# A change to a kernel

A Trainium2 kernel in raw Bass for eight cores. Each change is traced through the code before it is run; then its result is given, and at the end why.

## The inputs

From the reference program:

~~~python
D_MODEL = 1024
BATCH = 2
SEQ = 8192
DEPTH = 1
GRID_W = 64
HEAD_DIM = 64
A_Q_HEADS = 8
A_KV_HEADS = 2
A_GROUP = A_Q_HEADS // A_KV_HEADS
A_WIDTH = A_Q_HEADS * HEAD_DIM
B_HEADS = 4
B_V_DIM = 2 * HEAD_DIM
B_WIDTH = B_HEADS * B_V_DIM
ROPE_THETA = 10000.0
AXIAL_THETA = 10000.0
Q_BLOCK = 128
NORM_EPS = 1e-6
D_FF = -(-8 * D_MODEL // (3 * 256)) * 256
SPLIT_SIZES = (
    A_Q_HEADS * HEAD_DIM,
    A_KV_HEADS * HEAD_DIM,
    A_KV_HEADS * HEAD_DIM,
    B_HEADS * 2 * HEAD_DIM,
    B_HEADS * 2 * HEAD_DIM,
    B_HEADS * B_V_DIM,
    D_MODEL,
    D_MODEL,
)
IN_WIDTH = sum(SPLIT_SIZES)
def setup_inputs(seed: int = 0) -> dict:
    key = jax.random.key(seed)
    ks = jax.random.split(key, 20)
    def nrm(k, shape, scale):
        return jax.random.normal(k, shape, jnp.float32) * scale
    def gain(k, shape):
        return 1.0 + 0.02 * jax.random.normal(k, shape, jnp.float32)
    return {
        "x": nrm(ks[0], (BATCH, SEQ, D_MODEL), 1.0),
        "norm_mix": gain(ks[1], (DEPTH, D_MODEL)),
        "w_in": nrm(ks[2], (DEPTH, D_MODEL, IN_WIDTH), D_MODEL ** -0.5),
        "q_norm_a": gain(ks[3], (DEPTH, HEAD_DIM)),
        "k_norm_a": gain(ks[4], (DEPTH, HEAD_DIM)),
        "lambda_q1": nrm(ks[5], (DEPTH, HEAD_DIM), 0.1),
        "lambda_k1": nrm(ks[6], (DEPTH, HEAD_DIM), 0.1),
        "lambda_q2": nrm(ks[7], (DEPTH, HEAD_DIM), 0.1),
        "lambda_k2": nrm(ks[8], (DEPTH, HEAD_DIM), 0.1),
        "subln_b": gain(ks[9], (DEPTH, B_V_DIM)),
        "w_proj_a": nrm(ks[10], (DEPTH, A_WIDTH, D_MODEL), A_WIDTH ** -0.5),
        "w_proj_b": nrm(ks[11], (DEPTH, B_WIDTH, D_MODEL), B_WIDTH ** -0.5),
        "w_out": nrm(ks[12], (DEPTH, D_MODEL, D_MODEL), D_MODEL ** -0.5),
        "norm_ffn": gain(ks[13], (DEPTH, D_MODEL)),
        "w_gate_ffn": nrm(ks[14], (DEPTH, D_MODEL, D_FF), D_MODEL ** -0.5),
        "w_up_ffn": nrm(ks[15], (DEPTH, D_MODEL, D_FF), D_MODEL ** -0.5),
        "w_down_ffn": nrm(ks[16], (DEPTH, D_FF, D_MODEL), D_FF ** -0.5),
        "norm_final": gain(ks[17], (D_MODEL,)),
    }
~~~

## The kernel

This version passes the check below. Parts that the changes do not touch are left out, as marked.

~~~python
import math
from collections import namedtuple
from contextlib import ExitStack
import numpy as np
import concourse.bass as bass
import concourse.mybir as mybir
from concourse.bass_utils import run_bass_kernel_spmd
F32 = mybir.dt.float32
BF16 = mybir.dt.bfloat16
AF = mybir.ActivationFunctionType
ALU = mybir.AluOpType
AX = mybir.AxisListType
S = 8192
D = 1024
# ... lines 15 to 18 left out
NVEC = 3 * 1024 + 2 * 64 + 256
# ... lines 20 to 29 left out
def bc_mid(ap2d, h):
    (ps, pn), (s, n) = ap2d.ap
    return bass.AP(ap2d.tensor, ap2d.offset, [[ps, pn], [0, h], [s, n]])
def bc_last(ap2d, n):
    (ps, pn), (s, h) = ap2d.ap
    return bass.AP(ap2d.tensor, ap2d.offset, [[ps, pn], [s, h], [0, n]])
def bc_heads(ap3d, h):
    (ps, pn), (s0, n0), (s1, n1) = ap3d.ap
    return bass.AP(ap3d.tensor, ap3d.offset, [[ps, pn], [s0, n0], [0, h], [s1, n1]])
def heads(ap, h):
    return ap.rearrange("p (h d) -> p h d", h=h)
def wview(w, p=128):
    return w.ap().rearrange("(c p) n -> p c n", p=p)
# ... lines 43 to 45 left out
    def put(self, name, shape, dt):
        n = 4 if dt == F32 else 2
        for k in shape[1:]:
            n *= k
        t = self.nc.alloc_sbuf_tensor_at(name, shape, dt, offset=self.off)
        self.off += (n + 63) // 64 * 64
        assert self.off <= SBUF_END, (name, self.off)
        return t
    def many(self, k, name, shape, dt):
        return [self.put(f"{name}{i}", shape, dt) for i in range(k)]
def Sems(nc, es, prefix, names):
    return namedtuple("Sems", names)(*[es.enter_context(nc.semaphore(prefix + n)) for n in names.split()])
def build_program():
    nc = bass.Bass("TRN2", target_bir_lowering=False)
    def din(name, shape, dt=F32):
        return nc.dram_tensor(name, shape, dt, kind="ExternalInput")
    x_all = din("x_all", [S, D])
    tab_all = din("tab_all", [S, 256])
    w_kva = din("w_kva", [D, 256])
    w_kvb = din("w_kvb", [D, 1024])
    w_q = din("w_q", [D, 1024])
    w_g = din("w_g", [D, 2048])
    w_pa = din("w_pa", [512, D])
    w_pb = din("w_pb", [512, D])
    w_out = din("w_out", [D, D])
    w_gate = din("w_gate", [D, DFF])
# ... lines 72 to 77 stand in the diff
    kT_scr = nc.dram_tensor("kT_scr", [128, 5 * S], BF16, kind="Internal")
    vA_scr = nc.dram_tensor("vA_scr", [128, 64 * 130], BF16, kind="Internal")
    vB_scr = nc.dram_tensor("vB_scr", [128, 64 * 512], BF16, kind="Internal")
    xT_scr = nc.dram_tensor("xT_scr", [S, D], BF16, kind="Internal")
    g_scr = nc.dram_tensor("g_scr", [NOWN, 2048], BF16, kind="Internal")
    lA_scr = nc.dram_tensor("lA_scr", [16, 4 * 512], F32, kind="Internal")
    lB_scr = nc.dram_tensor("lB_scr", [16, 5 * 512], F32, kind="Internal")
    r_scr = nc.dram_tensor("r_scr", [32, 1024], F32, kind="Internal")
    ss_scr = nc.dram_tensor("ss_scr", [16, 512], F32, kind="Internal")
    rs_scr = nc.dram_tensor("rs_scr", [16, 512], F32, kind="Internal")
    wpa_scr = nc.dram_tensor("wpa_scr", [128, 4 * D], BF16, kind="Internal")
    wpb_scr = nc.dram_tensor("wpb_scr", [128, 4 * D], BF16, kind="Internal")
    wout_scr = nc.dram_tensor("wout_scr", [128, 8 * D], BF16, kind="Internal")
    wgate_scr = [nc.dram_tensor(f"wgate_scr{i}", [128, 8 * WIDTH[i]], BF16, kind="Internal") for i in range(6)]
    wup_scr = [nc.dram_tensor(f"wup_scr{i}", [128, 8 * WIDTH[i]], BF16, kind="Internal") for i in range(6)]
    wdown_scr = nc.dram_tensor("wdown_scr", [128, 22 * D], BF16, kind="Internal")
    x2_scr = nc.dram_tensor("x2_scr", [NOWN, D], F32, kind="Internal")
    with ExitStack() as es:
        es.enter_context(nc.allow_low_precision("bf16 matmul operands, fp32 accumulation"))
        PS = [es.enter_context(nc.psum_tensor(f"ps{i}", [128, 1024], F32)) for i in range(4)]
        m = SbufMap(nc, SBUF_FIRST)
        vec_b = m.put("vec_b", [128, NVEC], F32)
        ident_f = m.put("ident_f", [128, 128], F32)
        ident = m.put("ident_b", [128, 128], BF16)
        ones_f = m.put("ones_f", [128, 128], F32)
        ones_b = m.put("ones_b", [128, 128], BF16)
        eps_t = m.put("eps_t", [128, 1], F32)
# ... lines 105 to 114 stand in the diff
        gk_b = vec_b[:, 3136:3200]
        neglam_col = cst[:, 4:5]
        gcol = cst[:, 5:6]
        eps_col = eps_t[:, 0:1]
        qT_all = U1
        h2T = U1
        oaT = U2[:, 0:4 * NOWN].rearrange("p (h n) -> p h n", h=4)
        obT = U2[:, 4 * NOWN:8 * NOWN].rearrange("p (h n) -> p h n", h=4)
# ... lines 123 to 132 stand in the diff
        def const_dve(dve):
            dve.memset(ones_f[:], 1.0)
            dve.memset(ones_b[:], 1.0)
            dve.memset(eps_t[:], EPS)
            dve.wait_ge(c.idin, 16)
            dve.tensor_copy(ident[:], ident_f[:]).then_inc(c.ident, 1)
        def const_lam_dve(dve):
            dve.wait_ge(c.loaded, 32)
            dve.tensor_tensor(out=lam_w[:, 0:64], in0=vec_b[:, 3200:3264], in1=vec_b[:, 3264:3328], op=ALU.mult)
            dve.tensor_tensor(out=lam_w[:, 64:128], in0=vec_b[:, 3328:3392], in1=vec_b[:, 3392:3456], op=ALU.mult).then_inc(c.dve, 1)
            dve.wait_ge(c.dve, 1)
            dve.tensor_reduce(out=cst[:, 0:2], in_=lam_w[:].rearrange("p (a n) -> p a n", a=2), axis=AX.X, op=ALU.add).then_inc(c.dve, 1)
        def const_lam2_dve(dve):
            dve.wait_ge(c.act, 1)
            dve.tensor_tensor(out=cst[:, 4:5], in0=cst[:, 3:4], in1=cst[:, 2:3], op=ALU.subtract).then_inc(c.dve, 1)
            dve.wait_ge(c.dve, 3)
            dve.tensor_scalar(out=cst[:, 4:5], in0=cst[:, 4:5], scalar1=-LAMBDA_INIT, scalar2=None, op0=ALU.add)
            dve.tensor_scalar(out=cst[:, 5:6], in0=cst[:, 5:6], scalar1=1.0 - LAMBDA_INIT, scalar2=None, op0=ALU.mult).then_inc(c.dve, 1)
# ... lines 151 to 156 left out
        k_xt = m.many(4, "xt", [128, D], F32)
        k_junk = m.put("xjunk", [128, D], BF16)
        k_xg = m.many(3, "xg", [128, D], BF16)
        k_xT = m.many(4, "xT", [128, 8, 128], BF16)
# ... lines 161 to 166 left out
        k_zA = m.many(2, "zA", [128, 4, 128], F32)
        k_kg = m.put("kg", [128, 4, 128], F32)
        k_u1 = m.put("u1", [128, 512], F32)
        k_u2 = m.put("u2", [128, 512], F32)
        k_sqA = m.put("sqA", [128, 512], F32)
# ... lines 172 to 178 left out
        Wg = m.put("Wg", [128, 8, 2048], BF16)
        k_hs = m.put("hs", [128, 24], F32)
        q_hs = m.put("q_hs", [128, 24], F32)
        k_ss = m.put("xss", [128, 64], F32)
        k_ln = m.put("xln", [128, 4], F32)
        gx = m.put("gx", [128, 128], F32)
        xTo = [U2[:, i * 1024:(i + 1) * 1024].rearrange("p (c n) -> p c n", c=8) for i in range(4)]
        kstA = [U2[:, 6144 + i * 512:6656 + i * 512] for i in range(2)]
        k_postA = [U2[:, 7168 + i * 512:7680 + i * 512].rearrange("p (t c) -> p t c", t=4) for i in range(2)]
        WkvA = U2[:, 4096:6144].rearrange("p (c n) -> p c n", c=8)
        WkvB = U2[:, 8192:16384].rearrange("p (c n) -> p c n", c=8)
        Wq = U2[:, 16384:24576].rearrange("p (c n) -> p c n", c=8)
        q_Z = PS[0]
        pT_ap = PS[1][:, 0:512].bitcast(BF16)
        k_z = [PS[1][:, 512:768], PS[3][:, 512:768]]
        q_G = [PS[2][:, 0:512], PS[2][:, 512:1024]]
        pQT_ap = PS[3][:, 0:512].bitcast(BF16)
        pKT_ap = PS[3][:, 0:256].bitcast(BF16)
# ... lines 197 to 208 stand in the diff
        def xT_place(t):
            if t % 4 == 0:
                return xTo[t // 4 % 4], kxw[t // 4 % 4], t // 16
            n = t - t // 4 - 1
            return k_xT[n % 4], kxo[n % 4], n // 4
        def GATES(it):
            g, r = it // 4 - LAG, it % 4
# ... lines 216 to 237 stand in the diff
                        pool.wait_ge(c.loaded, 32)
                    pool.wait_ge(k.zA, 4 * (g + 1))
                    if g >= 1:
                        pool.wait_ge(k.u2, g)
                    pool.tensor_tensor(out=heads(k_kg[:].rearrange("p t c -> p (t c)"), 8), in0=heads(k_zA[g % 2][:].rearrange("p t c -> p (t c)"), 8),
                                       in1=bc_mid(gk_b, 8), op=ALU.mult).then_inc(k.kg, 1)
                if it >= 4 * LAG and it % 4 == 0:
                    qg_pool_tabx(pool, it // 4 - LAG)
            for g in range((NT + 4) // 4 - LAG + 1, NQ):
                qg_pool_tabx(pool, g)
        def qg_pool_tabx(pool, g):
            if g == 0:
                pool.wait_ge(k.gx, 1)
            pool.wait_ge(qt[g % 2], 16 * (g // 2 + 1))
            if g >= 2:
                pool.wait_ge(q.tA, g - 1)
            pool.tensor_tensor(out=q_tabx[g % 2][:], in0=q_tab[g % 2][:, 0:128], in1=gx[:], op=ALU.mult).then_inc(q.tabx, 1)
        def kv_load_tab(sp, g):
            if g >= 2:
                sp.wait_ge(k.u2, g - 1)
# ... lines 258 to 263 left out
        def kv_store_xT(sp, t):
            buf, sem, _ = xT_place(t)
            sp.wait_ge(k.xTe, t + 1)
            sp.dma_start(out=xT_scr.ap()[t * 128:(t + 1) * 128, :], in_=buf[:].rearrange("p c n -> p (c n)") if t % 4 else buf.rearrange("p c n -> p (c n)")).then_inc(sem, 16)
        def kv_store_vA(sp, g):
            sp.wait_ge(k.vA, 4 * (g + 1))
            sp.dma_start(out=vA_scr.ap()[:, g * 520:(g + 1) * 520], in_=vstA[g % 2][:].rearrange("p t c -> p (t c)")).then_inc(kvo[g % 2], 16)
        def kv_store_kT(sp, g):
            sp.wait_ge(k.kTe, g + 1)
# ... lines 273 to 276 left out
        def kv_sp(sp):
            for s_ in range(NIT + 5):
                t = s_
                if t < NT:
                    if t >= 4:
                        sp.wait_ge(k.xg, t - 3)
                        sp.wait_ge(k.ssq, t - 3)
                    sp.dma_start(out=k_xt[t % 4][:], in_=x_all.ap()[t * 128:(t + 1) * 128, :]).then_inc(kx[t % 4], 16)
# ... lines 285 to 309 left out
        def at_load0(sp, part):
            if part == 0:
                sp.wait_ge(k.xg, NT)
                sp.wait_ge(k.ssq, NT)
                sp.wait_ge(k.z, NT)
                sp.wait_ge(k.xT, NT)
# ... lines 316 to 319 left out
                sp.wait_ge(kko[0], 16 * (NG // 2 - 1))
                sp.wait_ge(kko[1], 16 * (NG // 2 - 1))
                sp.dma_start(out=kTs[0][:, 0:14 * 512], in_=kT_scr.ap()[:, 0:14 * 512]).then_inc(akv[0], 16)
                sp.dma_start(out=Vs[0][:], in_=vA_scr.ap()).then_inc(akv[0], 16)
            else:
                sp.wait_ge(kko[0], 16 * (NG // 2))
                sp.wait_ge(kko[1], 16 * (NG // 2))
                sp.dma_start(out=kTs[0][:, 14 * 512:S], in_=kT_scr.ap()[:, 14 * 512:S]).then_inc(a.klate, 16)
        def kv_pe_T(pe, t):
            pe.wait_ge(k.xg, t + 1)
            if t >= 1:
                pe.wait_ge(k.xTe, t)
            for cc in range(8):
                ins = pe.transpose(pT_ap[:, cc * 128:(cc + 1) * 128], k_xg[t % 3][:, cc * 128:(cc + 1) * 128], ident[:])
            ins.then_inc(k.xT, 1)
        def kv_pe_z(pe, t):
# ... lines 336 to 342 stand in the diff
                ins = pe.matmul(k_z[t % 2], lhsT=xT[:, cc, :], rhs=WkvA[:, cc, :], start=(cc == 0), stop=(cc == 7))
            ins.then_inc(k.z, 1)
        def kv_pe_kT(pe, g):
            pe.wait_ge(k.postA, g + 1)
            if g >= 2:
                pe.wait_ge(q.qTe, g - 1)
            elif g >= 1:
                pe.wait_ge(k.kTe, g)
            for jj in range(4):
                ins = pe.transpose(pKT_ap[:, jj * 128:(jj + 1) * 128], k_postA[g % 2][:, jj, :], ident[:])
            ins.then_inc(k.kT, 1)
# ... lines 354 to 360 stand in the diff
                pe.wait_ge(q.tB, g)
            for cc in range(8):
                pe.matmul(q_Z[:, 0:512], lhsT=xT[:, cc, :], rhs=Wq[:, cc, 0:512], start=(cc == 0), stop=(cc == 7))
                ins = pe.matmul(q_Z[:, 512:1024], lhsT=xT[:, cc, :], rhs=Wq[:, cc, 512:1024], start=(cc == 0), stop=(cc == 7))
            ins.then_inc(q.z, 1)
# ... lines 366 to 372 stand in the diff
                ins = pe.matmul(q_G[n % 2], lhsT=xT[:, cc, :], rhs=Wg[:, cc, (n % 4) * 512:(n % 4 + 1) * 512], start=(cc == 0), stop=(cc == 7))
            ins.then_inc(q.g, 1)
        def qg_pe_qT(pe, g):
            pe.wait_ge(q.postB, g + 1)
            pe.wait_ge(q.postA, g + 1)
            if g + 2 <= NG:
                pe.wait_ge(k.kTe, min(g + 2, NG))
            else:
                pe.wait_ge(q.qTe, g)
            for b in range(8):
                src = q_postA[g % 2] if b < 4 else q_postB[g % 2]
                ins = pe.transpose(pQT_ap[:, b * 128:(b + 1) * 128], src[:, (b % 4) * 128:(b % 4 + 1) * 128], ident[:])
            ins.then_inc(q.qT, 1)
        def kv_pe(pe):
            pe.wait_ge(c.ident, 1)
            kv_pe_T(pe, 0)
            for it in range(NIT):
                G, r = it // 4, it % 4
                g = G - LAG
                if it + 1 < NT:
                    kv_pe_T(pe, it + 1)
                if it < NT:
                    kv_pe_z(pe, it)
# ... lines 396 to 401 left out
                for n in GATES(it):
                    qg_pe_gate(pe, n)
        def kv_act_ssq(act, t):
            act.wait_ge(kx[t % 4], 16 * (t // 4 + 1))
            if t >= 1:
                act.wait_ge(k.ssq, t)
            act.activation(out=k_junk[:], in_=k_xt[t % 4][:], func=AF.Square, accum_out=k_ss[:, t:t + 1]).then_inc(k.ssq, 1)
        def kv_act_rs(act, g):
            four = slice(4 * g, 4 * g + 4)
            act.wait_ge(k.ssq, 4 * g + 4)
            if g >= 1:
                act.wait_ge(k.rsx, g)
            act.activation(out=k_ln[:], in_=k_ss[:, four], func=AF.Ln, scale=1.0 / D, bias=eps_col).then_inc(k.lnx, 1)
            act.wait_ge(k.lnx, g + 1)
            act.activation(out=k_rs[:, four], in_=k_ln[:], func=AF.Exp, scale=-0.5).then_inc(k.rsx, 1)
        def kv_act_hrs(act, g):
            act.wait_ge(k.hsum, g + 1)
            if g >= 1:
                act.wait_ge(k.hrs, g)
            act.activation(out=k_hs[:, 8:16], in_=k_hs[:, 0:8], func=AF.Ln, scale=1.0 / 64, bias=eps_col).then_inc(k.hln, 1)
            act.wait_ge(k.hln, g + 1)
            if g >= 1:
                act.wait_ge(k.postA, g)
            act.activation(out=k_hs[:, 16:24], in_=k_hs[:, 8:16], func=AF.Exp, scale=-0.5).then_inc(k.hrs, 1)
        def qg_act_hrs(act, g):
            act.wait_ge(q.hsum, g + 1)
            if g >= 1:
                act.wait_ge(q.hrs, g)
            act.activation(out=q_hs[:, 8:16], in_=q_hs[:, 0:8], func=AF.Ln, scale=1.0 / 64, bias=eps_col).then_inc(q.hln, 1)
            act.wait_ge(q.hln, g + 1)
            if g >= 1:
                act.wait_ge(q.postA, g)
            act.activation(out=q_hs[:, 16:24], in_=q_hs[:, 8:16], func=AF.Exp, scale=-0.5).then_inc(q.hrs, 1)
# ... lines 435 to 440 left out
        def kv_act(act):
            act.wait_ge(c.ident, 1)
            for t in range(4):
                kv_act_ssq(act, t)
            for it in range(NIT):
                G, r = it // 4, it % 4
# ... lines 447 to 456 left out
                if r == 1:
                    if 0 <= g < NQ:
                        act.wait_ge(q.z, g + 1)
                        if g >= 1:
                            act.wait_ge(q.hsum, g)
                        act.activation(out=q_sq[:], in_=q_Z[:, 0:512], func=AF.Square, scale=k_rs[:, 4 * g:4 * g + 1]).then_inc(q.sq, 1)
                    if 2 <= G < NG + 2:
                        n = G - 2
                        act.wait_ge(k.kT, n + 1)
                        if n >= 2:
                            act.wait_ge(kko[n % 2], 16 * (n // 2))
                        act.activation(out=kstA[n % 2], in_=pKT_ap, func=AF.Copy).then_inc(k.kTe, 1)
                    if 1 <= G < NG + 1:
                        n = G - 1
                        act.wait_ge(k.zA, 4 * (n + 1))
                        if n >= 1:
                            act.wait_ge(k.hsum, n)
                        act.activation(out=k_sqA[:], in_=k_zA[n % 2][:].rearrange("p t c -> p (t c)"), func=AF.Square).then_inc(k.sqA, 1)
# ... lines 475 to 480 stand in the diff
                if it + 4 < NT:
                    kv_act_ssq(act, it + 4)
        def kv_dve_xT(dve, t):
            buf, sem, before = xT_place(t)
            dve.wait_ge(k.xT, t + 1)
            if before:
                dve.wait_ge(sem, 16 * before)
                if t % 4:
                    told = [u for u in range(t) if u % 4 and u - u // 4 - 1 == t - t // 4 - 1 - 4][0]
                    dve.wait_ge(k.z, told + 1)
                else:
                    dve.wait_ge(q.g, 4 * (t // 4 - 4) + 4)
            dve.tensor_copy(buf[:].rearrange("p c n -> p (c n)") if t % 4 else buf.rearrange("p c n -> p (c n)"), pT_ap).then_inc(k.xTe, 1)
        def kv_dve_z(dve, t):
            g, j = t // 4, t % 4
            rs = k_rs[:, t:t + 1]
            zA = k_z[t % 2]
            dve.wait_ge(k.z, t + 1)
            if j == 0:
                dve.wait_ge(k.rsx, g + 1)
                if g >= 2:
                    dve.wait_ge(kvo[g % 2], 16 * (g // 2))
                    dve.wait_ge(k.kg, g - 1)
                    dve.wait_ge(k.sqA, g - 1)
            dve.tensor_scalar(out=k_zA[g % 2][:, j, :], in0=zA[:, 0:128], scalar1=rs, scalar2=None, op0=ALU.mult).then_inc(k.zA, 1)
            dve.tensor_scalar(out=heads(vstA[g % 2][:, j, :], 2)[:, :, 0:64], in0=heads(zA[:, 128:256], 2), scalar1=rs, scalar2=None,
                              op0=ALU.mult).then_inc(k.vA, 1)
        def kv_dve_norm(dve, g):
            tab = k_tab[g % 2]
            dve.wait_ge(k.sqA, g + 1)
            if g >= 1:
                dve.wait_ge(k.hln, g)
            dve.tensor_reduce(out=k_hs[:, 0:8], in_=heads(k_sqA[:], 8), axis=AX.X, op=ALU.add).then_inc(k.hsum, 1)
            dve.wait_ge(k.kg, g + 1)
            dve.wait_ge(kt[g % 2], 16 * (g // 2 + 1))
            if g >= 1:
                dve.wait_ge(k.postA, g)
            for half in range(2):
# ... lines 519 to 522 left out
                dve.tensor_tensor(out=u14, in0=kg4, in1=bc_heads(tab[:, two, 0:64], 2), op=ALU.mult)
                dve.tensor_tensor(out=u24[:, :, :, 0:32], in0=kg4[:, :, :, 32:64], in1=bc_heads(tab[:, two, 64:96], 2), op=ALU.mult)
                ins = dve.tensor_tensor(out=u24[:, :, :, 32:64], in0=kg4[:, :, :, 0:32], in1=bc_heads(tab[:, two, 96:128], 2), op=ALU.mult)
            ins.then_inc(k.u2, 1)
            dve.wait_ge(k.u2, g + 1)
            dve.tensor_tensor(out=k_u1[:], in0=k_u1[:], in1=k_u2[:], op=ALU.add).then_inc(k.usum, 1)
        def kv_dve_post(dve, g):
            dve.wait_ge(k.usum, g + 1)
            dve.wait_ge(k.hrs, g + 1)
            if g >= 2:
                dve.wait_ge(k.kT, g - 1)
            dve.tensor_tensor(out=heads(k_postA[g % 2].rearrange("p t c -> p (t c)"), 8), in0=heads(k_u1[:], 8),
                              in1=bc_last(k_hs[:, 16:24], 64), op=ALU.mult).then_inc(k.postA, 1)
        def qg_dve_rope(dve, z, tab, rs, sem):
            z3, t13, t23 = heads(z, 8), heads(k_t1[:], 8), heads(k_t2[:], 8)
            dve.scalar_tensor_tensor(out=t13, in0=z3, scalar=rs, in1=bc_mid(tab[:, 0:64], 8), op0=ALU.mult, op1=ALU.mult)
            dve.scalar_tensor_tensor(out=t23[:, :, 0:32], in0=z3[:, :, 32:64], scalar=rs, in1=bc_mid(tab[:, 64:96], 8), op0=ALU.mult, op1=ALU.mult)
            dve.scalar_tensor_tensor(out=t23[:, :, 32:64], in0=z3[:, :, 0:32], scalar=rs, in1=bc_mid(tab[:, 96:128], 8),
                                     op0=ALU.mult, op1=ALU.mult).then_inc(sem, 1)
        def qg_dve_B(dve, g):
            dve.wait_ge(q.sq, g + 1)
            if g >= 1:
                dve.wait_ge(q.hln, g)
            dve.tensor_reduce(out=q_hs[:, 0:8], in_=heads(q_sq[:], 8), axis=AX.X, op=ALU.add).then_inc(q.hsum, 1)
            dve.wait_ge(qt[g % 2], 16 * (g // 2 + 1))
            if g >= 1:
                dve.wait_ge(q.usum, g)
# ... lines 550 to 554 left out
        def qg_dve_A(dve, g):
# ... lines 556 to 559 left out
            if g >= 2:
                dve.wait_ge(q.postA, g - 1)
            dve.tensor_tensor(out=q_uq[g % 2][:], in0=k_t1[:], in1=k_t2[:], op=ALU.add).then_inc(q.usum, 1)
        def qg_dve_post(dve, g):
            dve.wait_ge(q.usum, g + 1)
            dve.wait_ge(q.hrs, g + 1)
            if g >= 2:
                dve.wait_ge(q.qT, g - 1)
            dve.tensor_tensor(out=heads(q_postA[g % 2][:], 8), in0=heads(q_uq[g % 2][:], 8), in1=bc_last(q_hs[:, 16:24], 64), op=ALU.mult).then_inc(q.postA, 1)
        def kv_dve(dve):
            dve.memset(vstA[0][:], 1.0)
            dve.memset(vstA[1][:], 1.0).then_inc(k.ones, 1)
            dve.wait_ge(k.ones, 1)
            kv_dve_xT(dve, 0)
            for it in range(NIT):
                G, r = it // 4, it % 4
                g = G - LAG
                if it + 1 < NT:
                    kv_dve_xT(dve, it + 1)
                if it == 5:
                    const_lam_dve(dve)
                    dve.tensor_copy(gx[:, 0:64], gq_b)
                    dve.tensor_copy(gx[:, 64:96], vec_b[:, 3104:3136])
                    dve.tensor_copy(gx[:, 96:128], vec_b[:, 3072:3104]).then_inc(k.gx, 1)
                if it == 12:
                    const_lam2_dve(dve)
                if 0 <= it - 1 < NT:
                    kv_dve_z(dve, it - 1)
# ... lines 588 to 597 left out
        def after_front(e):
            e.wait_ge(q.qTe, NQ)
            e.wait_ge(q.gst, 4 * NQ)
            e.wait_ge(k.kTe, NG)
            e.wait_ge(q.postA, NQ)
# ... lines 603 to 641 left out
        jx = [es.enter_context(nc.semaphore(f"j_xin{i}")) for i in range(3)]
        jvo = [es.enter_context(nc.semaphore(f"j_vout{i}")) for i in range(2)]
        jko = [es.enter_context(nc.semaphore(f"j_kout{i}")) for i in range(2)]
        jb = Sems(nc, es, "j_", "z vB zk post kT kTe")
        akv = [es.enter_context(nc.semaphore(f"a_kv{i}")) for i in range(2)]
        a = Sems(nc, es, "a_", "klate s p half pv lb acc oc oev lev lout l8 sum8 l2 r8 rsc rb oaT L0 l0c ddy dds dsq ss ssc sso c4 cln crs rso rsb obT")
# ... lines 648 to 674 left out
        def job_store_k(sp, gr):
            sp.wait_ge(jb.kTe, 4 * (gr + 1))
            sp.dma_start(out=kT_scr.ap()[:, S:5 * S].rearrange("p (b n) -> p b n", b=4)[:, :, gr * 512:(gr + 1) * 512], in_=j_k[gr % 2]).then_inc(jko[gr % 2], 16)
        def at_sp_sums(sp, ch):
            sp.wait_ge(a.lev, ch + 1)
            if ch < 16:
# ... lines 681 to 684 left out
                sp.dma_start(out=l8[:, 0:4, :], in_=bass.AP(lA_scr, ch * 2048, [[4, 128], [512, 4], [1, 4]])).then_inc(a.l8, 16)
            else:
# ... lines 687 to 692 left out
                sp.dma_start(out=l8[:], in_=bass.AP(lB_scr, n * 2560, [[4, 128], [512, 5], [1, 4]])).then_inc(a.l8, 16)
        def at_sp_recip(sp, ch):
            sp.wait_ge(a.r8, ch + 1)
            sp.dma_start(out=bass.AP(r_scr, ch * 1024, [[4, 128], [512, 2], [1, 4]]), in_=r8[:]).then_inc(a.rsc, 16)
# ... lines 697 to 701 left out
            sp.dma_start(out=r_f[:], in_=bass.AP(r_scr, ch * 1024, [[0, 128], [1, 1024]])).then_inc(a.rb, 16)
        def at_sp_ss(sp, n):
# ... lines 704 to 708 left out
            sp.dma_start(out=c4[:, 0, :], in_=bass.AP(ss_scr, n * 512, [[4, 128], [1, 4]])).then_inc(a.c4, 16)
        def at_sp_rs(sp, n):
            sp.wait_ge(a.crs, n + 1)
            sp.dma_start(out=bass.AP(rs_scr, n * 512, [[4, 128], [1, 4]]), in_=c4[:, 2, :]).then_inc(a.rso, 16)
# ... lines 713 to 715 left out
            sp.dma_start(out=rs_f[:], in_=bass.AP(rs_scr, n * 512, [[0, 128], [1, 512]])).then_inc(a.rsb, 16)
# ... lines 717 to 778 left out
            pe.matmul(L0_ap, lhsT=ones_f[:], rhs=accL[n % 2][:], start=True, stop=True).then_inc(a.L0, 1)
        def at_pe_ss(pe, n, ss_ap):
            pe.wait_ge(a.dsq, n + 1)
            pe.wait_ge(a.l0c, n + 1)
            pe.matmul(ss_ap, lhsT=ones_f[:], rhs=sq[:], start=True, stop=True).then_inc(a.ss, 1)
        def job_pe_kT(pe, jn):
            pe.wait_ge(jb.post, 2 * (jn + 1))
            pe.wait_ge(jb.vB, 2 * jn + 1)
            for b in range(4):
                ins = pe.transpose(j_H.bitcast(BF16)[:, b * 128:(b + 1) * 128], j_post[jn % 2][:, b * 128:(b + 1) * 128], ident[:])
            ins.then_inc(jb.kT, 1)
        def job_pe(pe, slot, second):
            jn, i = slot // 4, slot % 4
            if second:
                pass
            elif i == 0:
                pe.wait_ge(jx[jn % 3], 32 * (jn // 3 + 1))
# ... lines 796 to 802 stand in the diff
                pe.wait_ge(jb.kTe, jn + 1)
            c0 = 512 + 256 * i if i < 2 else 256 * (i - 2)
            for cc in range(4 * second, 4 * second + 4):
                ins = pe.matmul(j_H, lhsT=j_xT[jn % 3][:, cc, :], rhs=WkvB[:, cc, c0:c0 + 256], start=(cc == 0), stop=(cc == 7))
            if second:
                ins.then_inc(jb.z, 1)
        def at_pe_half(pe, g, e, start, stop):
            V3 = Vs[slot_of[g // 256]][:, 0:64 * 128].rearrange("p (t c) -> p t c", c=128)
            for mp, r0 in ((0, 64 * e), (1, 64 - 64 * e)):
                ins = pe.matmul(O_ap[:, 512 * mp:512 * mp + 512], lhsT=V3[r0:r0 + 64, g % 64, :], rhs=p_sb[g % NPB][r0:r0 + 64, 512 * mp:512 * mp + 512],
                                start=start, stop=stop)
            return ins
        def at_pe_first(pe, g):
            at_pe_half(pe, g, g % 2, g % 64 == 0, False).then_inc(a.half, 1)
        def at_pe_second(pe, g):
            pe.wait_ge(a.half, g - GB + 1)
            at_pe_half(pe, g, 1 - g % 2, False, g % 64 == 63).then_inc(a.pv, 1)
        def at_pe(pe):
            after_front(pe)
            nxt = 0
            for g in range(NSTEP):
# ... lines 824 to 860 left out
                elif t % 4 == 3:
# ... lines 862 to 898 left out
        def at_dve_oaT(dve, ch):
# ... lines 900 to 902 left out
            dve.tensor_tensor(out=oaT[0:64, u, cols], in0=o_f[0:64, 0:512], in1=r_f[0:64, 0:512], op=ALU.mult)
            dve.tensor_tensor(out=oaT[64:128, u, cols], in0=o_f[0:64, 512:1024], in1=r_f[0:64, 512:1024], op=ALU.mult).then_inc(a.oaT, 1)
# ... lines 905 to 909 left out
        def at_dve_rB(dve, n):
# ... lines 911 to 917 left out
            dve.tensor_scalar(out=r8[:, 1, :], in0=s8[:, 1, :], scalar1=neglam_col, scalar2=None, op0=ALU.mult).then_inc(a.r8, 1)
        def at_dve_dd(dve, n, part):
            if part == 0:
# ... lines 921 to 923 left out
                dve.tensor_tensor(out=dd[:, 0:512], in0=o_f[:, 0:512], in1=r_f[:, 0:512], op=ALU.mult)
            elif part == 1:
                dve.tensor_tensor(out=dd[:, 512:1024], in0=o_f[:, 512:1024], in1=r_f[:, 512:1024], op=ALU.mult).then_inc(a.ddy, 1)
            elif part == 2:
                dve.wait_ge(a.ddy, n + 1)
                dve.tensor_tensor(out=dd[:, 0:512], in0=dd[:, 0:512], in1=dd[:, 512:1024], op=ALU.add).then_inc(a.dds, 1)
            else:
                dve.wait_ge(a.dds, n + 1)
                dve.tensor_tensor(out=sq[:], in0=dd[:, 0:512], in1=dd[:, 0:512], op=ALU.mult).then_inc(a.dsq, 1)
# ... lines 933 to 937 left out
        def at_dve_ob(dve, n):
            h, qc = n // 4, n % 4
            dve.wait_ge(a.rsb, 16 * (n + 1))
            dve.scalar_tensor_tensor(out=obT[:, h, qc * 512:(qc + 1) * 512], in0=dd[:, 0:512], scalar=gcol, in1=rs_f[:],
                                     op0=ALU.mult, op1=ALU.mult).then_inc(a.obT, 1)
# ... lines 943 to 949 left out
        def job_dve_kT(dve, jn):
            gr, jj = jn // 4, jn % 4
            dve.wait_ge(jb.kT, jn + 1)
            if jj == 0 and gr >= 2:
                dve.wait_ge(jko[gr % 2], 16 * (gr // 2))
            dve.tensor_copy(j_k[gr % 2][:, :, jj * 128:(jj + 1) * 128], j_H.bitcast(BF16).rearrange("p (b n) -> p b n", b=4)).then_inc(jb.kTe, 1)
        def job_dve_v(dve, slot):
# ... lines 957 to 963 left out
            dve.tensor_scalar(out=j_v[gr % 2][:, jj, 256 * i:256 * i + 256], in0=j_H, scalar1=k_rs[:, jn:jn + 1], scalar2=None,
                              op0=ALU.mult).then_inc(jb.vB, 1)
        def job_dve_k(dve, slot):
# ... lines 967 to 974 left out
            dve.scalar_tensor_tensor(out=t13, in0=z3, scalar=rs, in1=bc_mid(tab[:, 0:64], 4), op0=ALU.mult, op1=ALU.mult)
            dve.scalar_tensor_tensor(out=t23[:, :, 0:32], in0=z3[:, :, 32:64], scalar=rs, in1=bc_mid(tab[:, 64:96], 4), op0=ALU.mult, op1=ALU.mult)
            dve.scalar_tensor_tensor(out=t23[:, :, 32:64], in0=z3[:, :, 0:32], scalar=rs, in1=bc_mid(tab[:, 96:128], 4),
                                     op0=ALU.mult, op1=ALU.mult).then_inc(jb.zk, 1)
            dve.wait_ge(jb.zk, n + 1)
            if i == 0 and jn >= 2:
                dve.wait_ge(jb.kT, jn - 1)
# ... lines 982 to 1039 left out
        w = Sems(nc, es, "w_", "in_")
        def cast_pool(pool):
            i = 0
            for src, scr, kc, parts in ((w_pa, wpa_scr, 4, 1), (w_pb, wpb_scr, 4, 1), (w_out, wout_scr, 8, 1), (w_down, wdown_scr, 22, 4)):
                for part in range(parts):
                    k0, k1 = part * kc // parts, (part + 1) * kc // parts
                    pool.wait_ge(a.pv, 64 * i + 36)
                    pool.dma_start(out=scr.ap().rearrange("p (c n) -> p c n", c=kc)[:, k0:k1, :], in_=wview(src)[:, k0:k1, :]).then_inc(w.in_, 16)
                    i += 1
            for sc in range(6):
                c0, c1 = sc * 512, sc * 512 + WIDTH[sc]
                for src, scr in ((w_gate, wgate_scr[sc]), (w_up, wup_scr[sc])):
                    pool.wait_ge(a.pv, 64 * i + 36)
                    pool.dma_start(out=scr.ap().rearrange("p (c n) -> p c n", c=8), in_=wview(src)[:, :, c0:c1]).then_inc(w.in_, 16)
# ... lines 1054 to 1073 left out
        mx = [es.enter_context(nc.semaphore(f"m_xin{i}")) for i in range(NP3)]
        mg = [es.enter_context(nc.semaphore(f"m_gin{i}")) for i in range(NP3)]
        mo = [es.enter_context(nc.semaphore(f"m_out{i}")) for i in range(2)]
        fg = [es.enter_context(nc.semaphore(f"f_wg{i}")) for i in range(2)]
        p = Sems(nc, es, "m_", "ya yb ta tb ysum yT ypT xo x2 ssq lnx rsx h2 h2tr h2T")
        f = Sems(nc, es, "f_", "gu e a y x3 o")
# ... lines 1080 to 1135 left out
        def mix_pe_xo(pe, t):
# ... lines 1137 to 1143 left out
            for cc in range(8):
                for hf in range(2):
                    ins = pe.matmul(XO[:, hf * 512:(hf + 1) * 512], lhsT=m_ypT[t % 2][:, cc, :], rhs=Wout[:, cc, hf * 512:(hf + 1) * 512],
                                    start=(cc == 0), stop=(cc == 7))
            ins.then_inc(p.xo, 1)
        def mix_pe_yT(pe, t):
# ... lines 1150 to 1154 left out
            for cc in range(8):
                ins = pe.transpose(pYT_ap[:, cc * 128:(cc + 1) * 128], m_yb[t % 2][:, cc * 128:(cc + 1) * 128], ident[:])
            ins.then_inc(p.yT, 1)
        def mix_pe_hT(pe, t):
# ... lines 1159 to 1163 left out
            for cc in range(8):
                ins = pe.transpose(pHT_ap[:, cc * 128:(cc + 1) * 128], m_h2[t % 2][:, cc * 128:(cc + 1) * 128], ident[:])
# ... lines 1166 to 1191 left out
        def mix_act_norm(act, t):
            st = m_st[t % 2]
            act.wait_ge(p.x2, t + 1)
            if t >= 1:
                act.wait_ge(p.ssq, t)
            if t >= 2:
                act.wait_ge(p.h2, t - 1)
            act.activation(out=m_junk[:], in_=m_x2[t % 2][:], func=AF.Square, accum_out=st[:, 0:1]).then_inc(p.ssq, 1)
            act.wait_ge(p.ssq, t + 1)
            act.activation(out=st[:, 1:2], in_=st[:, 0:1], func=AF.Ln, scale=1.0 / D, bias=eps_col).then_inc(p.lnx, 1)
            act.wait_ge(p.lnx, t + 1)
            act.activation(out=st[:, 2:3], in_=st[:, 1:2], func=AF.Exp, scale=-0.5).then_inc(p.rsx, 1)
# ... lines 1204 to 1220 left out
        def mix_dve_ta(dve, t):
# ... lines 1222 to 1225 left out
            dve.tensor_tensor(out=m_ta[:], in0=PS[0][:], in1=m_gt[t % NP3][:, 0:1024], op=ALU.mult).then_inc(p.ta, 1)
        def mix_dve_tb(dve, t):
            dve.wait_ge(p.yb, t + 1)
            dve.tensor_tensor(out=m_tb[:], in0=PS[1][:], in1=m_gt[t % NP3][:, 1024:2048], op=ALU.mult).then_inc(p.tb, 1)
# ... lines 1230 to 1240 left out
        def mix_dve_h2(dve, t):
            dve.wait_ge(p.rsx, t + 1)
            if t >= 2:
                dve.wait_ge(p.h2tr, t - 1)
            dve.scalar_tensor_tensor(out=m_h2[t % 2][:], in0=m_x2[t % 2][:], scalar=m_st[t % 2][:, 2:3], in1=gffn_b,
                                     op0=ALU.mult, op1=ALU.mult).then_inc(p.h2, 1)
# ... lines 1247 to 1279 left out
        fx = [es.enter_context(nc.semaphore(f"f_xin{i}")) for i in range(2)]
        fo = [es.enter_context(nc.semaphore(f"f_out{i}")) for i in range(2)]
# ... lines 1282 to 1311 left out
        def ff_pe_pair(pe, n):
# ... lines 1313 to 1325 left out
            for cc in range(8):
                pe.matmul(GU[:, 0:512], lhsT=Wgs[i][:, cc, cols], rhs=h2T[:, cc, tk], start=(cc == 0), stop=(cc == 7))
            for cc in range(8):
                ins = pe.matmul(GU[:, 512:1024], lhsT=Wus[i][:, cc, cols], rhs=h2T[:, cc, tk], start=(cc == 0), stop=(cc == 7))
# ... lines 1330 to 1362 left out
        def ff_act_norm(act, t):
            act.wait_ge(f.x3, t + 1)
            if t >= 1:
                act.wait_ge(f.o, t)
                act.wait_ge(p.ssq, NQ + t)
            act.activation(out=f_junk[:], in_=f_x3[:], func=AF.Square, accum_out=f_st[:, 0:1]).then_inc(p.ssq, 1)
            act.wait_ge(p.ssq, NQ + t + 1)
            act.activation(out=f_st[:, 1:2], in_=f_st[:, 0:1], func=AF.Ln, scale=1.0 / D, bias=eps_col).then_inc(p.lnx, 1)
            act.wait_ge(p.lnx, NQ + t + 1)
            act.activation(out=f_st[:, 2:3], in_=f_st[:, 1:2], func=AF.Exp, scale=-0.5).then_inc(p.rsx, 1)
# ... lines 1373 to 1381 left out
        def ff_dve(dve):
            for grp in range(2):
                for j in range(44):
# ... lines 1385 to 1388 left out
                    dve.tensor_tensor(out=aT[:, kk, hf * 512:(hf + 1) * 512], in0=f_e[n % 2][:], in1=PS[n % 2][:, 512:1024], op=ALU.mult).then_inc(f.a, 1)
                for tt in range(8):
# ... lines 1391 to 1397 left out
                    dve.wait_ge(p.rsx, NQ + t + 1)
                    if t >= 2:
                        dve.wait_ge(fo[i], 16 * (t // 2))
                    dve.scalar_tensor_tensor(out=f_o[i][:], in0=f_x3[:], scalar=f_st[:, 2:3], in1=gfin_b, op0=ALU.mult, op1=ALU.mult).then_inc(f.o, 1)
        sp, pool, pe, act, dve = nc.sync, nc.gpsimd, nc.tensor, nc.scalar, nc.vector
# ... lines 1403 to 1425 left out
def _rope_tab(ang):
    c, s = np.cos(ang), np.sin(ang)
    return np.concatenate([c, c], axis=1), np.concatenate([-s, s], axis=1)
def _host_inputs(inputs):
    f = lambda a: np.ascontiguousarray(np.asarray(a, dtype=np.float32))
    x = f(inputs["x"])
    w_in = f(inputs["w_in"])[0]
    w_kva = w_in[:, 512:768]
    w_kvb = np.concatenate([w_in[:, 1792:2304], w_in[:, 1280:1792]], axis=1)
    order = [0, 4, 1, 5, 2, 6, 3, 7]
    aq = np.concatenate([w_in[:, h * 64:(h + 1) * 64] for h in order], axis=1)
    w_q = np.concatenate([aq, w_in[:, 768:1280]], axis=1)
    w_g = w_in[:, 2304:4352]
    vecs = np.concatenate([f(inputs["norm_mix"])[0], f(inputs["norm_ffn"])[0], f(inputs["norm_final"]),
                           f(inputs["q_norm_a"])[0], f(inputs["k_norm_a"])[0],
                           f(inputs["lambda_q1"])[0], f(inputs["lambda_k1"])[0], f(inputs["lambda_q2"])[0], f(inputs["lambda_k2"])[0]])[None, :]
    pos = np.arange(S, dtype=np.float32)
    inv16 = (10000.0 ** (-np.arange(0, 32, 2, dtype=np.float32) / 32)).astype(np.float32)
    inv32 = (10000.0 ** (-np.arange(0, 64, 2, dtype=np.float32) / 64)).astype(np.float32)
    row = np.floor(pos / 64).astype(np.float32)
    col = (pos - row * 64).astype(np.float32)
    angA = np.concatenate([row[:, None] * inv16[None, :], col[:, None] * inv16[None, :]], axis=1).astype(np.float32)
    ang1 = (pos[:, None] * inv32[None, :]).astype(np.float32)
    tcA, tsA = _rope_tab(angA)
    tc1, ts1 = _rope_tab(ang1)
    tab = np.ascontiguousarray(np.concatenate([tcA, tsA, tc1, ts1], axis=1).astype(np.float32))
    common = {
# ... lines 1453 to 1458 stand in the diff
    in_maps = []
    for c in range(8):
        b, qb = c // 4, c % 4
        m = dict(common)
        own = np.arange(qb * NOWN, (qb + 1) * NOWN).reshape(NQ, 1, 128)
        other = np.concatenate([np.arange(0, qb * NOWN), np.arange((qb + 1) * NOWN, S)]).reshape(NQ, 3, 128)
        rows = np.concatenate([own, other], axis=1).reshape(S)
        m["x_all"] = x[b][rows]
        m["tab_all"] = tab[rows]
        in_maps.append(m)
    return in_maps
def kernel(**inputs):
    in_maps = _host_inputs(inputs)
    if "nc" not in _NC_CACHE:
        _NC_CACHE["nc"] = build_program()
    nc = _NC_CACHE["nc"]
    res = run_bass_kernel_spmd(nc, in_maps, core_ids=list(range(8)))
    outp = np.empty((2, S, D), dtype=np.float32)
# ... lines 1477 to 1480 left out
~~~

## The check

Each version is built for the chip and then run in the instruction-level simulator with its race detector on. The run must end, and the outputs must be finite and agree with the reference within bounds. A version can fail by a data race, a semaphore race, a deadlock, NaN or inf, wrong values, a read of memory that it has not written, or a refusal by the build. The simulator fills memory that was never written with NaN and refuses most reads of bytes that still belong to an earlier tile. The race detector takes semaphore waits and drains, with what follows from them, as order. Queue order serves between TensorE's matmuls and transposes, except in the row-tile case below; on another engine it does not order a compute instruction's write after an earlier compute instruction's read, whatever the distance. It also counts as data races, when nothing orders them, two engines on one PSUM bank and 32-partition quadrant, reads included; two matmuls from different row tiles of one tiling mode into one bank and quadrant; and two Pool instructions in which different Q7 cores both read or both write the same 16 partitions, the cores being counted from each operand's start partition. A wait on an engine's compute instruction covers its earlier compute instructions. Most reads of SBUF or PSUM bytes last written under another tensor's name are refused, padding included.

## Change 1, to the kernel above

~~~diff
--- before.py
+++ after.py
@@ -72,6 +72,7 @@
     w_up = din("w_up", [D, DFF])
     w_down = din("w_down", [DFF, D])
     vecs = din("vecs", [1, NVEC])
+    gmix_col = din("gmix_col", [128, 8])
     subln_col = din("subln_col", [128, 1])
     ident_in = din("ident", [128, 128])
     out = nc.dram_tensor("out", [NOWN, D], F32, kind="ExternalOutput")
@@ -105,10 +106,10 @@
         cst = m.put("cst", [128, 16], F32)
         lam_w = m.put("lam_w", [128, 128], F32)
         k_rs = m.put("xrs", [128, 64], F32)
+        gcol8 = m.put("gcol8", [128, 8], F32)
         U1 = m.put("U1", [128, 8, NOWN], BF16)
         U2 = m.put("U2", [128, 12 * NOWN], BF16)
         stage_off = m.off
-        gmix_b = vec_b[:, 0:1024]
         gffn_b = vec_b[:, 1024:2048]
         gfin_b = vec_b[:, 2048:3072]
         gq_b = vec_b[:, 3072:3136]
@@ -123,10 +124,10 @@
         aT = U2[:, 0:22 * 1024].rearrange("p (k n) -> p k n", k=22)
         pYT_ap = PS[2][:, 0:512].bitcast(BF16)
         pHT_ap = PS[2][:, 512:1024].bitcast(BF16)
-        c = Sems(nc, es, "c_", "idin gmix loaded ident dve act")
+        c = Sems(nc, es, "c_", "idin gcol loaded ident dve act")
         def const_sp(sp):
             sp.dma_start(out=ident_f[:], in_=ident_in.ap()).then_inc(c.idin, 16)
-            sp.dma_start(out=vec_b[:, 0:1024], in_=bass.AP(vecs, 0, [[0, 128], [1, 1024]])).then_inc(c.gmix, 16)
+            sp.dma_start(out=gcol8[:], in_=gmix_col.ap()).then_inc(c.gcol, 16)
         def const_rest_sp(sp):
             sp.dma_start(out=vec_b[:, 1024:NVEC], in_=bass.AP(vecs, 1024, [[0, 128], [1, NVEC - 1024]])).then_inc(c.loaded, 16)
             sp.dma_start(out=cst[:, 5:6], in_=subln_col.ap()).then_inc(c.loaded, 16)
@@ -197,12 +198,13 @@
         kx = [es.enter_context(nc.semaphore(f"k_xin{i}")) for i in range(4)]
         kt = [es.enter_context(nc.semaphore(f"k_tab{i}")) for i in range(2)]
         qt = [es.enter_context(nc.semaphore(f"q_tab{i}")) for i in range(2)]
+        kws = [es.enter_context(nc.semaphore(f"k_win{i}")) for i in range(4)]
         kxo = [es.enter_context(nc.semaphore(f"k_xTout{i}")) for i in range(4)]
         kxw = [es.enter_context(nc.semaphore(f"k_xTown{i}")) for i in range(4)]
         kko = [es.enter_context(nc.semaphore(f"k_kout{i}")) for i in range(2)]
         kvo = [es.enter_context(nc.semaphore(f"k_vout{i}")) for i in range(2)]
         qout = [es.enter_context(nc.semaphore(f"q_gout{i}")) for i in range(4)]
-        k = Sems(nc, es, "k_", "wa wq wg wb ones ssq lnx rsx xg xT xTe z zA vA kg sqA hsum hln hrs u2 usum postA kT kTe gx")
+        k = Sems(nc, es, "k_", "ws ones ssq lnx rsx xg xT xTe z zA vA kg sqA hsum hln hrs u2 usum postA kT kTe gx")
         q = Sems(nc, es, "q_", "z g gst sq hsum hln hrs tabx tB postB tA usum postA qT qTe")
         def own_it(g):
             return 4 * (g + LAG)
@@ -216,22 +218,55 @@
             if not 0 <= g < NQ:
                 return []
             return [4 * g + b for b in ([], [0], [1, 2], [3])[r]]
+        def w_stage(n):
+            if n < 13:
+                return U1[:, 2 * (n % 4):2 * (n % 4) + 2, :].rearrange("p b n -> p (b n)").bitcast(F32)
+            return U1[:, 2 * (n % 4):2 * (n % 4) + 2, 1024:2048].bitcast(F32)
+        def w_load(pool, n):
+            if n >= 4:
+                pool.wait_ge(k.ws, n - 3)
+            if n == 0:
+                pool.dma_start(out=w_stage(0).rearrange("p (c n) -> p c n", c=8), in_=wview(w_kva)).then_inc(kws[0], 16)
+            elif n < 5:
+                pool.dma_start(out=w_stage(n).rearrange("p (c n) -> p c n", c=2), in_=wview(w_q)[:, 2 * n - 2:2 * n, :]).then_inc(kws[n % 4], 16)
+            elif n < 13:
+                pool.dma_start(out=w_stage(n), in_=wview(w_g)[:, n - 5, :]).then_inc(kws[n % 4], 16)
+            else:
+                pool.dma_start(out=w_stage(n), in_=wview(w_kvb)[:, n - 13, :].rearrange("p (b n) -> p b n", b=2)).then_inc(kws[n % 4], 16)
+        def w_scale(pool, n):
+            pool.wait_ge(kws[n % 4], 16 * (n // 4 + 1))
+            if n == 0:
+                pool.wait_ge(c.gcol, 16)
+                for cc in range(8):
+                    ins = pool.tensor_scalar(out=WkvA[:, cc, :], in0=w_stage(0)[:, cc * 256:(cc + 1) * 256], scalar1=gcol8[:, cc:cc + 1], scalar2=None, op0=ALU.mult)
+            elif n < 5:
+                for cc in range(2 * n - 2, 2 * n):
+                    ins = pool.tensor_scalar(out=Wq[:, cc, :], in0=w_stage(n)[:, (cc % 2) * 1024:(cc % 2 + 1) * 1024], scalar1=gcol8[:, cc:cc + 1], scalar2=None, op0=ALU.mult)
+            elif n < 13:
+                ins = pool.tensor_scalar(out=Wg[:, n - 5, :], in0=w_stage(n), scalar1=gcol8[:, n - 5:n - 4], scalar2=None, op0=ALU.mult)
+            else:
+                ins = pool.tensor_scalar(out=WkvB[:, n - 13, :].rearrange("p (b n) -> p b n", b=2), in0=w_stage(n), scalar1=gcol8[:, n - 13:n - 12], scalar2=None, op0=ALU.mult)
+            ins.then_inc(k.ws, 1)
+        def WEIGHTS(it):
+            return {2: [0], 3: [1, 2], 4: [3, 4], 5: [5, 6], 6: [7, 8], 7: [9, 10], 8: [11, 12]}.get(it, [])
         def kv_pool(pool):
-            pool.dma_start(out=WkvA, in_=wview(w_kva)).then_inc(k.wa, 16)
-            pool.wait_ge(c.gmix, 16)
+            for n in range(4):
+                w_load(pool, n)
             for it in range(NT + 6):
                 t = it
                 if t < NT:
                     pool.wait_ge(kx[t % 4], 16 * (t // 4 + 1))
                     if t >= 3:
                         pool.wait_ge(k.xT, t - 2)
-                    pool.tensor_tensor(out=k_xg[t % 3][:], in0=k_xt[t % 4][:], in1=gmix_b, op=ALU.mult).then_inc(k.xg, 1)
-                if it < 4:
-                    pool.dma_start(out=Wq[:, 2 * it:2 * it + 2, :], in_=wview(w_q)[:, 2 * it:2 * it + 2, :]).then_inc(k.wq, 16)
-                if 3 <= it < 7:
-                    pool.dma_start(out=Wg[:, :, (it - 3) * 512:(it - 2) * 512], in_=wview(w_g)[:, :, (it - 3) * 512:(it - 2) * 512]).then_inc(k.wg, 16)
-                if 32 <= it < 48 and it % 2 == 0:
-                    pool.dma_start(out=WkvB[:, it // 2 - 16, :], in_=wview(w_kvb)[:, it // 2 - 16, :]).then_inc(k.wb, 16)
+                    pool.tensor_copy(k_xg[t % 3][:], k_xt[t % 4][:]).then_inc(k.xg, 1)
+                for n in WEIGHTS(it):
+                    w_scale(pool, n)
+                    if n + 4 < 13:
+                        w_load(pool, n + 4)
+                if 12 <= it < 20:
+                    w_load(pool, it + 1)
+                if 16 <= it < 24:
+                    w_scale(pool, it - 3)
                 if 6 <= it < NT + 4 and it % 4 == 2:
                     g = it // 4 - 1
                     if g == 0:
@@ -336,7 +371,7 @@
             xT, _, _ = xT_place(t)
             pe.wait_ge(k.xTe, t + 1)
             if t == 0:
-                pe.wait_ge(k.wa, 16)
+                pe.wait_ge(k.ws, 1)
             if t >= 2:
                 pe.wait_ge(k.vA, t - 1)
             for cc in range(8):
@@ -354,7 +389,7 @@
         def qg_pe_q(pe, g):
             xT, _, _ = xT_place(4 * g)
             if g == 0:
-                pe.wait_ge(k.wq, 64)
+                pe.wait_ge(k.ws, 5)
             else:
                 pe.wait_ge(q.sq, g)
                 pe.wait_ge(q.tA, g)
@@ -366,7 +401,7 @@
         def qg_pe_gate(pe, n):
             xT, _, _ = xT_place(4 * (n // 4))
             if n == 0:
-                pe.wait_ge(k.wg, 64)
+                pe.wait_ge(k.ws, 13)
             if n >= 2:
                 pe.wait_ge(q.gst, n - 1)
             for cc in range(8):
@@ -475,6 +510,10 @@
                 if r == 3:
                     if 0 <= g - 1 < NQ:
                         act.wait_ge(q.qT, g)
+                        if g - 1 == 0:
+                            act.wait_ge(k.ws, 13)
+                        if g - 1 == 8:
+                            act.wait_ge(k.ws, 21)
                         act.activation(out=qT_all[:, :, (g - 1) * 128:g * 128], in_=pQT_ap.rearrange("p (b n) -> p b n", b=8), func=AF.Copy).then_inc(q.qTe, 1)
                 for n in GATES(it):
                     qg_act_gate(act, n)
@@ -796,7 +835,7 @@
                 if jn >= 1:
                     pe.wait_ge(jb.vB, 2 * jn)
                 else:
-                    pe.wait_ge(k.wb, 128)
+                    pe.wait_ge(k.ws, 21)
             elif i <= 2:
                 pe.wait_ge(jb.zk, 2 * jn + i)
             else:
@@ -1453,6 +1492,7 @@
         "w_kva": np.ascontiguousarray(w_kva), "w_kvb": np.ascontiguousarray(w_kvb), "w_q": np.ascontiguousarray(w_q), "w_g": np.ascontiguousarray(w_g),
         "w_pa": np.concatenate([f(inputs["w_proj_a"])[0][h * 64:(h + 1) * 64] for h in order], axis=0), "w_pb": f(inputs["w_proj_b"])[0], "w_out": f(inputs["w_out"])[0],
         "w_gate": f(inputs["w_gate_ffn"])[0], "w_up": f(inputs["w_up_ffn"])[0], "w_down": f(inputs["w_down_ffn"])[0],
+        "gmix_col": np.ascontiguousarray(f(inputs["norm_mix"])[0].reshape(8, 128).T),
         "vecs": np.ascontiguousarray(vecs), "subln_col": np.ascontiguousarray(f(inputs["subln_b"])[0][:, None]),
         "ident": np.eye(128, dtype=np.float32),
     }
~~~

### Trace

1. Hunks in order.
 - A new DRAM input `gmix_col` [128, 8].
 - A new SBUF tile `gcol8` [128, 8] F32, and `gmix_b` is removed.
 - Semaphore `c.gmix` becomes `c.gcol`, and `const_sp` loads `gcol8` where it loaded `vec_b[:, 0:1024]`.
 - New semaphores `kws[0..3]`; `wa wq wg wb` become one `k.ws`.
 - New helpers `w_stage`, `w_load`, `w_scale`, `WEIGHTS`. The first eight columns' worth of `kv_pool` is rewritten: copies in place of multiplies, and staged weight loads in U1.
 - PE waits: `k.wa, 16` becomes `k.ws, 1`; `k.wq, 64` becomes `k.ws, 5`; `k.wg, 64` becomes `k.ws, 13`; `k.wb, 128` becomes `k.ws, 21`.
 - ACT gains `k.ws` waits before writes to `qT_all`.
 - The host adds the `gmix_col` array.

2. Does moving the gain onto the weights keep the values? `reshape(8, 128).T` gives element [p, c] = norm_mix[128c + p]. `wview` maps row 128c + p to [p, c, n]. The transposes put column 128·cc + p of x at partition p of chunk cc. So `scalar1=gcol8[:, cc:cc + 1]` multiplies the matching row. `k_rs` comes from `k_xt`, not from `k_xg`, so it is unchanged. All four weights that meet xT (WkvA, Wq, Wg, WkvB) pass through `w_scale`. Algebra agrees.

3. Does a read of `vec_b[:, 0:1024]` survive? The only printed reader was `gmix_b` in the removed multiply. The other printed views start at column 1024. Some lines are left out; no printed line reads it.

4. Stage shapes. U1 is [128, 8, 2048] BF16 (the reshape of `rows` and `h2T` use NOWN = S/4 = 2048). For n < 13, two rows of 2048 BF16 are 4096 elements, bitcast to 2048 F32. n = 0 loads 8 × 256 = 2048; n = 1..4 load 2 × 1024; n = 5..12 load 2048. For n ≥ 13, two rows of 1024 BF16 give [128, 2, 512] F32, and the source 1024 is split as b = 2. All counts agree. The DMA is F32 to F32 on Pool, so no cast remains; the cast to BF16 is made by `tensor_scalar`, SBUF to SBUF on GpSimd, with a [128, 1] F32 scalar in SBUF. No PSUM operand is involved, and every operand starts at partition 0, so each Q7 core keeps to its own partitions.

5. Who writes `gcol8` before its first read? `sp.dma_start(out=gcol8[:], ...).then_inc(c.gcol, 16)`, and `w_scale(pool, 0)` holds `pool.wait_ge(c.gcol, 16)` before the first use. Later scales follow on the same engine. Closed by that wait.

6. First trips of the pool queue. Loads 0..3 go out with no wait, to slots 0..3. it = 0, 1, 2 copy x tiles. At it = 2, `w_scale(0)` waits for `kws[0]` ≥ 16 and brings `k.ws` to 1; load 4 then waits for `k.ws` ≥ 1, which is met once that scale completes. PE's `kv_pe_z(0)` wants `k.ws` ≥ 1, and pool reaches that scale needing only kx[0..2]; there is no cycle. At it = 3, pool needs `k.xT` ≥ 1, which `kv_pe_T(0)` gives before any z.

7. Middle trips. it = 3: scale 1, load 5 (waits 2), scale 2, load 6 (waits 3). it = 4: scales 3, 4, loads 7 (waits 4), 8 (waits 5). it = 5: scales 5, 6, loads 9 (6), 10 (7). it = 6: scales 7, 8, loads 11 (8), 12 (9). it = 7: scales 9, 10; n + 4 = 13 and 14 are not below 13, so no load. it = 8: scales 11, 12. After it = 8, `k.ws` can reach 13 and no further. Each load n follows scale n − 4 here, so every wait of n − 3 is for a scale already issued. The `kws[n % 4]` thresholds 16·(n//4 + 1) run 16, 32, 48, 64 for slot 0 (n = 0, 4, 8, 12), one load in flight per semaphore. That part holds.

8. Now the WkvB trips, where load and scale are issued by different conditions:
 `if 12 <= it < 20: w_load(pool, it + 1)`
 `if 16 <= it < 24: w_scale(pool, it - 3)`
 The load is first in the body. it = 12: load 13 waits for `k.ws` ≥ 10. it = 13: load 14 waits for 11. it = 14: load 15 waits for 12. it = 15: load 16 waits for 13. All are met by the 13 scales issued through it = 8.

9. it = 16: `w_load(pool, 17)` executes `pool.wait_ge(k.ws, n - 3)`, that is `k.ws` ≥ 14. What gives the fourteenth increment? The only increment of `k.ws` is `ins.then_inc(k.ws, 1)` at the end of `w_scale`, and the fourteenth call is `w_scale(13)`, reached when it − 3 = 13, so it = 16, by the second line above. That call is later on the same Pool queue than the wait. At the wait `k.ws` is at most 13. Could another engine raise it? In the diff ACT and PE only wait on `k.ws`. So Pool waits for an instruction behind its own wait: it cannot proceed.

10. Does the rest stop too? Pool never reaches the copy of x tile 17, so `k.xg` stays at 17 and `kv_pe_T(17)` waits for 18 for ever; DVE and ACT stall behind it, and SP stalls on `k.xg`. The run cannot end. No schedule avoids this, since the numbers are fixed at build.

11. Could something fail earlier? Stage slot reuse by loads 4..12 is after the scale that read the slot, through `k.ws`. Load 13 writes slot 1 at columns 1024:2048, last read by scale 9, whose completion is `k.ws` ≥ 10. `qT_all` block 0 is written by ACT only after `act.wait_ge(k.ws, 13)`, which covers all full-width stages; columns below 1024 are not touched by n ≥ 13. Block 8 starts at column 1024 and waits for 21. PE's reads of Wq at 5 scales (n = 0..4) and Wg at 13 match. WkvA at 4096:6144, WkvB at 8192:16384 and Wq at 16384:24576 of U2 do not overlap. `k_xg` reuse still waits for `k.xT`. No earlier race is seen on the printed lines.

12. Weighing. `gcol8` adds 64 bytes padded, a small growth. The values and slot order are sound in the first thirteen weights. The certain fault is the wait for `k.ws` ≥ 14 placed before the only instruction that can supply it, at it = 16 of `kv_pool`. The forecast is a deadlock.

Verdict before the run: it deadlocks (chance of passing: 2 in 100).

### Result

The version deadlocked.

~~~text
DeadlockException: Deadlock detected!
simulate(): machine quiescent with 5 timeline(s) still parked — deadlock:
  Core 0: PL waits for an instruction of its own.
  Core 0: PL is stuck at I-1958 (EventSemaphore, just before kernel.py:235): k_ws (Sem134) is 13 and must be >= 14. PL I-1961 (TensorScalarPtr, kernel.py:248) would add 1, but comes 3 instructions after this wait, on the same engine; 7 more instructions would add to it.
  Core 0: DVE is stuck at I-44231 (EventSemaphore, just before kernel.py:532): k_xT (Sem140) is 17 and must be >= 18. PE I-2753 (Matmult, kernel.py:368) would add 1, but comes 9 instructions after I-2744, where PE is stuck; 46 more instructions would add to it.
  Core 0: ACT is stuck at I-33466 (EventSemaphore, just before kernel.py:497): q_z (Sem156) is 2 and must be >= 3. PE I-2782 (Matmult, kernel.py:399) would add 1, but comes 38 instructions after I-2744, where PE is stuck; 13 more instructions would add to it.
  Core 0: SP is stuck at I-291 (EventSemaphore, just before kernel.py:319): k_xg (Sem139) is 17 and must be >= 18. PL I-1967 (TensorCopy, kernel.py:261) would add 1, but comes 9 instructions after I-1958, where PL is stuck; 46 more instructions would add to it.
  Core 0: PE is stuck at I-2744 (EventSemaphore, just before kernel.py:368): k_xg (Sem139) is 17 and must be >= 18. PL I-1967 (TensorCopy, kernel.py:261) would add 1, but comes 9 instructions after I-1958, where PL is stuck; 46 more instructions would add to it.
~~~

## Trying a fix

Step 9 found this: PL I-1958 is load 17's wait for k_ws 14, stuck at 13, and PL I-1961, three instructions later, is scale 13. The repair must issue scale n - 4 before load n; exchanging the two conditions does so and keeps the prefetch distance.

~~~diff
--- before.py
+++ after.py
@@ -264,8 +264,8 @@
                     if n + 4 < 13:
                         w_load(pool, n + 4)
+                if 16 <= it < 24:
+                    w_scale(pool, it - 3)
                 if 12 <= it < 20:
                     w_load(pool, it + 1)
-                if 16 <= it < 24:
-                    w_scale(pool, it - 3)
                 if 6 <= it < NT + 4 and it % 4 == 2:
                     g = it // 4 - 1
~~~

At `it` = 16 to 19, scales 13 to 16 now precede loads 17 to 20, whose waits ask for 14 to 17. Scales 17 to 20 follow at 20 to 23 and bring `k.ws` to 21, as ACT and PE need. No count or byte of space changes. The remaining risk is a fault beyond the old stopping point, above all another user of the `WkvB` columns on left-out lines, now written from `it` = 16; the printed lines show none. Chance of passing: 87 in 100.

The patched version passed the check.

The pass confirms that scale before load ends the deadlock; the patched version was not run on a chip. The patch cures the fault and gives up nothing: load 17 needs scale 13 anyway. By the same count, issuing each of loads 13 to 20 one trip later, at `it` = 13 to 20, would also end the deadlock; that version was not run. "the printed lines show none" is false: `obT` and `aT` also view the `WkvB` columns, for later phases, and the run reported no race there.

## Why change 1 failed

The rule comes from the code: a wait that precedes, on the same queue, every instruction able to satisfy it never ends. Before the change the `WkvB` loads went straight to their place, with no staging slot to free and so no such wait.

A chip would hang as well (not run): the increments still to come, I-1961 and the 7 more that the message counts, are those of scales 13 to 20, all behind the wait on Pool's queue, and the Trainium skill's page on debugging hangs lists unsatisfiable semaphore waits as a cause of kernel hangs.

The trace in hindsight. Steps 8 and 9 decided it, and they hold. Step 10's 17 for `k.xg` also recounts: tiles 0 to 16 are copied before the stuck load.

Step 1 is loose in "The first eight columns' worth of `kv_pool` is rewritten": no columns are involved; the edit covers weight handling through `it` = 23.

Step 3 rests partly on left-out lines about readers of `vec_b[:, 0:1024]`. The patched version's pass settles that doubt for the simulator, together with step 11's slot order.

To carry over. When one in-order queue both loads a reused staging slot and runs the consumer that frees it, tabulate each trip's wait value against the increments already issued on that queue, especially at the first trip where two ranges of the loop overlap.
